# A change to a kernel

A Trainium2 kernel in Tile. Each change is traced through the code before it is run; then its result is given, and at the end why.

## The inputs

From the reference program:

~~~python
D_MODEL = 2048
BATCH = 1
SEQ = 512
DEPTH = 2
DEC_BATCH = 8
DEC_SEQ = 16
PAST_LEN = 512
CHUNK = 64
Q_BLOCK = 128
N_MIXERS = 2
N_SB_LAYERS = (DEPTH + 1) // 2
N_GLA_LAYERS = DEPTH // 2
SB_HEADS = 16
SB_HEAD_DIM = D_MODEL // SB_HEADS
SB_WIDTH = SB_HEADS * SB_HEAD_DIM
GLA_HEADS = 4
GLA_DK = (D_MODEL // 2) // GLA_HEADS
GLA_DV = D_MODEL // GLA_HEADS
GLA_GATE_RANK = 16
GLA_TAU = 16.0
GLA_IN = 2 * GLA_HEADS * GLA_DK + 2 * GLA_HEADS * GLA_DV + GLA_GATE_RANK
EPS = 1e-6
kernel_name = "sb_gla_hybrid_stream_step"
_drawn_inputs = setup_inputs
def setup_inputs(seed: int = 0) -> dict:
    key = jax.random.key(seed)
    ks = jax.random.split(key, 18)
    nrm = lambda k, shape, s: jax.random.normal(k, shape, jnp.float32) * s
    D = D_MODEL
    return {
        "x_prompt": nrm(ks[0], (BATCH, SEQ, D), 1.0),
        "x_sample": nrm(ks[1], (DEC_BATCH, DEC_SEQ, D), 1.0),
        "cache_sb_k": nrm(ks[2], (N_SB_LAYERS, DEC_BATCH, PAST_LEN, SB_HEADS, SB_HEAD_DIM), 1.0),
        "cache_sb_v": nrm(ks[3], (N_SB_LAYERS, DEC_BATCH, PAST_LEN, SB_HEADS, SB_HEAD_DIM), 1.0),
        "state_gla": nrm(ks[4], (N_GLA_LAYERS, DEC_BATCH, GLA_HEADS, GLA_DK, GLA_DV), 1.0),
        "c_prompt": nrm(ks[5], (BATCH, D), 1.0),
        "c_sample": nrm(ks[6], (DEC_BATCH, D), 1.0),
        "w_ada": nrm(ks[7], (DEPTH, D, 3 * D), 0.5 * D ** -0.5),
        "b_ada": nrm(ks[8], (DEPTH, 3 * D), 0.01),
        "norm_g": 1.0 + nrm(ks[9], (DEPTH, D), 0.01),
        "sb_w_in": nrm(ks[10], (N_SB_LAYERS, D, 4 * SB_WIDTH), D ** -0.5),
        "sb_w_out": nrm(ks[11], (N_SB_LAYERS, SB_WIDTH, D), SB_WIDTH ** -0.5),
        "gla_w_in": nrm(ks[12], (N_GLA_LAYERS, D, GLA_IN), D ** -0.5),
        "gla_w_a2": nrm(ks[13], (N_GLA_LAYERS, GLA_GATE_RANK, GLA_HEADS * GLA_DK), GLA_GATE_RANK ** -0.5),
        "gla_b_a": nrm(ks[14], (N_GLA_LAYERS, GLA_HEADS * GLA_DK), 0.1),
        "gla_norm_g": 1.0 + nrm(ks[15], (N_GLA_LAYERS, GLA_HEADS * GLA_DV), 0.01),
        "gla_w_out": nrm(ks[16], (N_GLA_LAYERS, GLA_HEADS * GLA_DV, D), (GLA_HEADS * GLA_DV) ** -0.5),
        "final_norm_g": 1.0 + nrm(ks[17], (D,), 0.01),
    }
def setup_inputs(seed=0):
    import zlib
    import numpy as np
    out = dict(_drawn_inputs(seed))
    spreads = {}
    factors = {'norm_g': 4.673, 'gla_norm_g': 51.159, 'final_norm_g': 31.798, 'gla_b_a': 3.318}
    for name, (base, spread) in spreads.items():
        noise = np.random.default_rng([zlib.crc32(name.encode()), seed]).standard_normal(out[name].shape)
        drawn = base * np.exp(spread * noise) if base else spread * noise
        out[name] = __import__('jax').numpy.asarray(drawn.astype(out[name].dtype))
    for name, factor in factors.items():
        out[name] = (out[name] * factor).astype(out[name].dtype)
    return out
~~~

## The kernel

This version passes the check below. Parts that the changes do not touch are left out, as marked.

~~~python
from contextlib import ExitStack
import concourse.bass as bass
import concourse.tile as tile
from concourse import mybir
from concourse.masks import make_identity
from concourse._compat import with_exitstack
F32 = mybir.dt.float32
F32R = mybir.dt.float32r
U32 = mybir.dt.uint32
BF16 = mybir.dt.bfloat16
AF = mybir.ActivationFunctionType
ALU = mybir.AluOpType
P = 128
D = 2048
KT = D // P
NP = 512
NB = 8
NT = 16
T = NP + NB * NT
NSEQ = NB + 1
# ... lines 21 to 32 left out
NPAIR = HEADS // 2
# ... lines 34 to 36 left out
def hybrid_step_kernel(ctx: ExitStack, tc: tile.TileContext, A: dict, O: list):
# ... lines 38 to 43 left out
    mm, turn_block = nc.tensor.matmul, nc.tensor.transpose
# ... lines 45 to 53 left out
    def block(x):
        pe["now"] += 0.11
        return x
    def load(out, in_):
        nc.sync.dma_start(out=out, in_=in_)
# ... lines 59 to 61 left out
        nc.gpsimd.dma_start(out=out, in_=in_)
    ctx.enter_context(tc.manual_schedule(engines={PE}))
    cp = ctx.enter_context(tc.tile_pool(name="cp", bufs=1))
    hp = ctx.enter_context(tc.tile_pool(name="hp", bufs=1, reuse_waits="tile"))
    wp = ctx.enter_context(tc.tile_pool(name="wp", bufs=3))
    banks = ctx.enter_context(ExitStack())
    dp = ctx.enter_context(tc.tile_pool(name="dp", bufs=1, space=bass.MemoryType.DRAM))
# ... lines 69 to 81 stand in the diff
    nc.gpsimd.memset(mhalf, -0.5)
    cols = cp.tile([P, 120], F32, name="cols")
    sh_t, sc_t = {}, {}
    for n, t in (("sh", sh_t), ("sc", sc_t)):
        t[1] = cp.tile([P, KT, NSEQ], F32, name=f"{n}1")
    gate_d = [dp.tile([NSEQ, D], F32, name=f"gate{i}") for i in range(2)]
    hs = [slice(0, HALF), slice(HALF, T)]
    x1_d = [dp.tile([P, D], F32, name=f"x1_{a}") for a in range(TOK)]
    og_d = [dp.tile([P, 4, T], F32, name=f"og_{h}") for h in range(GH)]
    gq_d, gk_d = ([dp.tile([P, 2, T], F32, name=f"{n}_{h}") for h in range(GH)] for n in ("gq", "gk"))
    gr_d = [dp.tile([P, 4, T], F32, name=f"gr_{h}") for h in range(GH)]
    gv_d = [[dp.tile([T, 512], F32, name=f"gv_{h}_{d}") for d in range(2)] for h in range(GH)]
    alr_d, wa2_d = (dp.tile([96, n], F32, name=name) for name, n in (("alr_d", T), ("wa2_d", GH * 256)))
    q_d, k_d, z_d = ([dp.tile([P, 2, T], F32, name=f"{n}_{p}") for p in range(NPAIR)] for n in ("qd", "kd", "zd"))
    v_d = [dp.tile([T, 256], F32, name=f"vd_{p}") for p in range(NPAIR)]
    h21_d = [dp.tile([P, 8, HALF], F32, name=f"h21_{i}") for i in range(2)]
    def halves(hi, lo, x, e=None):
        nc.scalar.copy(hi, x)
        (e or dve).tensor_tensor(lo, x, hi.bitcast(F32), op=ALU.subtract)
    ring3 = {"n": 0, "pool": None, "tags": ("wh", "wl")}
    def split(x):
        n = ring3["n"] = ring3["n"] + 1
        third = ring3["pool"] is not None and n % 3 == 0
# ... lines 105 to 109 left out
    def wraw(src, a, n):
        r = wp.tile([P, 1024], F32, tag="wr", name="wr", bufs=WR)[:, :a * n]
        load(r.rearrange("p (a n) -> p a n", a=a), src)
# ... lines 113 to 115 left out
    def wpiece(src, a, n):
        return wsplit(wraw(src, a, n), a)
    def ada_mod(pool, ring, i, j0, ns, tag, group, pace=None, close=None):
        w, each = P * ns, 2 // ns
        src = A["w_ada"][i].rearrange("(p kt) (q m) -> p kt q m", kt=KT, q=3)
        acc = None
        for kt in range(0, KT, each * group):
            rs = []
            for k in range(kt, kt + each * group, each):
                r = ring()
                for e in range(each):
                    load(r[:, 4 * w * e:4 * w * e + 4 * w].rearrange("p (q m) -> p q m", q=2),
                         src[:, k + e, 0:2, 256 * j0:256 * j0 + 2 * w])
                rs.append(r.rearrange("p (e q c) -> p e q c", e=each, q=4))
            yield step(pace(group) if pace else 0.5, tiled=True)
            if acc is None:
                acc = bank(tag)
            for m in range(each * group):
                for q in range(4):
                    mm(acc[32 * q:32 * q + 32, :w], cT[:, kt + m, :], by(cT[:, kt + m, :], rs[m // each][:, m % each, q, :]),
# ... lines 136 to 140 left out
        yield step(1.5, tp=1)
        tp = bank("tp")
        for s in range(ns):
            turn_block(tp[:, P * s:P * s + P], block(row[:, P * s:P * s + P]), ident)
# ... lines 145 to 153 left out
    def ada_gate(pool, ring, i, tag, group, cT, halves_=(0, 1)):
        src = A["w_ada"][i].rearrange("(p kt) n -> p kt n", kt=KT)
        for hf in halves_:
            bias = pool.tile([P, 256], F32, tag="ada_bg", name="ada_bg")
            acc = None
            for j in range(4):
                n0 = 2 * D + 1024 * hf + 256 * j
                load(bias[32 * j:32 * j + 32, :], A["b_ada"][i, n0:n0 + 256].partition_broadcast(32))
            for kt in range(0, KT, group):
                rs = []
                for k in range(kt, kt + group):
                    r = ring()
                    load(r, src[:, k, 2 * D + 1024 * hf:2 * D + 1024 * hf + 1024])
                    rs.append(r)
                yield step(0.5, tiled=True)
                if acc is None:
                    acc = bank(tag)
                for m, r in enumerate(rs):
                    for j in range(4):
                        mm(acc[32 * j:32 * j + 32, :256], cT[:, kt + m, :], by(cT[:, kt + m, :], r[:, 256 * j:256 * j + 256]),
# ... lines 174 to 190 left out
    def turned_wide(wide, bc, a):
        tp = bank("tp")
        mm(tp[:, :P], wide, by(wide, ident), start=True, stop=True)
        nc.scalar.copy(bc[:, P * a:P * a + P], tp[:, :P])
    def scaled(t, i, j, xs, bc, c0=0, c1=T):
        w = slice(c0, min(c1, NP))
        for e, x in enumerate(xs):
# ... lines 198 to 200 left out
        if c1 <= NP:
            return
        for e, x in enumerate(xs):
            dve.tensor_tensor(t[:, e, NP:], x[:, NP:], bc[:, NP:], op=ALU.mult)
        ts = t[:, :, NP:].rearrange("p e (b t) -> p e b t", b=NB)
        for o, tab in ((ALU.mult, sc_t[i]), (ALU.add, sh_t[i])):
            dve.tensor_tensor(ts, ts, tab[:, 2 * j:2 * j + 2, 1:].unsqueeze(3).to_broadcast([P, 2, NB, NT]), op=o)
    def slot(n, shape=(P, T), dt=F32R, name="h"):
        return hp.tile(list(shape), dt, tag=f"t{n}", name=name)
    def x_src(a):
        if a < 4:
            return A["x_prompt"][0, P * a:P * a + P, :]
        return A["x_sample"].rearrange("b t d -> (b t) d")
    def step(wait=0.0, tp=0, z=0, tiled=False):
        return wait, tp, z, tiled
    class Side:
# ... lines 217 to 221 left out
        def after(self, wait, what):
            self.due.append((pe["now"] + wait, what))
        def share(self, **bufs):
            self.free = {k: [0.0] * n for k, n in bufs.items()}
        def add(self, gen):
            self.lanes.append([gen, None])
            self.next(self.lanes[-1])
        def next(self, lane):
            what = next(lane[0], None)
            if what is None:
# ... lines 232 to 242 left out
        def tick(self):
            while self.due and self.due[0][0] <= pe["now"]:
                self.due.pop(0)[1]()
# ... lines 246 to 250 left out
                    ran = True
            tiled = [x for x in due if x in self.lanes and x[1][2]]
            if tiled and pe["now"] >= self.tiled_at + self.every:
                for x in tiled:
                    if self.fits(x):
                        self.run(x)
                        ran = True
# ... lines 258 to 266 stand in the diff
    def drive(*gens):
        for g in gens:
            for _ in g:
                side.tick()
    def hs_gemm512(hT, w, n0, evac, mid=None, toks=range(TOK), piece=wpiece, k0=0, nk=KT):
        acc = {a: bank("mm") for a in toks}
        src = w.rearrange("(kt p) n -> p kt n", p=P)
        for pc in range(nk // 2):
            if pc == min(2, nk // 2 - 1) and mid is not None:
# ... lines 276 to 278 left out
            wh, wl = piece(src[:, k0 + 2 * pc:k0 + 2 * pc + 2, n0:n0 + 512], 2, 512)
            for a in toks:
                c = slice(P * a, P * a + P)
                for k2 in range(2):
                    kt = k0 + 2 * pc + k2
                    h, lo = hT[kt]
                    for l, r, first, last in ((h, wh, True, False), (h, wl, False, False), (lo, wh, False, True)):
                        mm(acc[a], l[:, c], by(l[:, c], r[:, k2, :]), start=kt == k0 and first,
# ... lines 287 to 292 left out
    def gate_bc(pool, i, c, bufs=2):
# ... lines 294 to 296 left out
        for b in range(NB):
            load(g[NT * b:NT * b + NT, 1, :], gate_d[i][1 + b, cs].partition_broadcast(NT))
        return g
    class Quarters:
        def __init__(self):
            self.lower, self.upper, self.whole, self.middle = [None] * 8, [None] * 8, [None] * 8, [None] * 8
            self.sums, self.exact, self.owed = [[None] * 8 for _ in range(4)], [None] * 8, []
# ... lines 304 to 310 left out
        def scale(self, i, j, xT, bc, pool=None, pairs_of=None):
            xs = xT[2 * j:2 * j + 2]
            t = pairs_of(j) if pool is None else pool.tile([P, 2, T], F32, tag="mod", name="mod", bufs=2)
# ... lines 314 to 341 left out
        def add_up(self, *a):
            for _ in self.adding(*a):
                pass
            self.settle()
        def settle(self):
            if self.owed:
                (self.owed.pop())()
        def adding(self, j, pool, places):
            (a0, a1), (b0, b1) = [[t[:, c] for c in hs] for t in self.exact[j]]
            for m in range(2):
# ... lines 352 to 360 left out
                nc.scalar.copy(two[:, 0:4:2], x)
                yield
                self.settle()
                self.owed.append(lambda two=two, x=x: dve.tensor_tensor(
# ... lines 365 to 378 left out
    def six(h, w, n0, acc, until, asked, first=0):
        src = w.rearrange("(kt p) n -> p kt n", p=P)
        def piece(j):
            asked()
            return wraw(src[:, 2 * j:2 * j + 2, n0:n0 + 512], 2, 512)
# ... lines 384 to 390 left out
        for m, (j, a) in enumerate(parts):
# ... lines 392 to 401 left out
            for e in range(2):
                hi, lo = h.middle[j] if (a, e) == (2, 0) else h.rows(j + 8 * e, P * a, P)
                for l, r, begun, last in ((hi, wh, True, False), (hi, wl, False, False), (lo, wh, False, True)):
                    mm(acc[a], l, by(l, r[:, e, :]), start=j == 0 and e == 0 and begun,
                       stop=j == 7 and e == 1 and last)
            yield
    def ask_quarter(r, w, n0, i, j):
        src = w.rearrange("(kt p) n -> p kt n", p=P)
        load(r.rearrange("p (k n) -> p k n", k=8), src[:, i:i + 15:2, n0 + P * j:n0 + P * j + P])
        return r
    def by_sevens(h, w, wq, jobs, given=None, sums=None):
# ... lines 413 to 423 left out
        def weights():
            n0 = jobs[0][0]
            nxt = early + [quarter_of(*((wq, "wb", 4) if given else (wp, "wr", WR)), n0, 1, 0)]
            for i, _ in enumerate(jobs):
# ... lines 428 to 430 left out
                own = sums if i == 0 and sums else dve
                own.tensor_tensor(t3, b22, b12, op=ALU.subtract)
                own.tensor_tensor(b12, b12, b11, op=ALU.subtract)
                if own is dve:
                    yield first
                own.tensor_tensor(b11, t3, b11, op=ALU.add)
                if own is not dve:
# ... lines 438 to 440 left out
                own.tensor_tensor(b21, b21, b11, op=ALU.subtract)
# ... lines 442 to 451 left out
        ahead.append(next(coming))
        yield
        def ready():
            while len(ahead) < 3:
                x = next(coming, None)
                if x is None:
                    break
                ahead.append(x)
            return ahead.pop(0)
        def product(acc, acts, start):
            wh, wl = ready()
            for k in range(8):
                hi, lo = acts[k]
                for l, r, first, last in ((wh, hi, True, False), (wh, lo, False, False), (wl, hi, False, True)):
                    mm(acc, l[:, k, :], by(l[:, k, :], r), start=start and k == 0 and first, stop=k == 7 and last,
                       skip_group_check=True)
# ... lines 468 to 471 left out
        for i, (_, done) in enumerate(jobs):
            out = [slot(8 + 2 * (i % 2) + n, dt=F32, name="out") for n in range(2)]
            m1, u = slot(14, (P, HALF), F32, "m1"), slot(15, (P, 2, HALF), F32, "u")
            x = bank("mm")[:, :HALF]
            yield from product(x, quarter["11"], True)
            nc.scalar.copy(m1, x)
            yield
            y = bank("mm")[:, :HALF]
# ... lines 480 to 483 left out
            nc.scalar.copy(out[0][:, hs[0]], x)
# ... lines 485 to 488 left out
            z = bank("mm")[:, :HALF]
# ... lines 490 to 499 left out
    def plain(h, src, parts, upper=None, apart=False):
        todo = [(n0, k0, leave) for n0, leave in parts for k0 in (8, 0)]
        def piece(n):
            if n < len(todo):
                n0, k0, _ = todo[n]
                return wraw(src[:, k0 // 8:k0 // 8 + 15:2, n0:n0 + P], 8, P)
# ... lines 506 to 508 left out
        for n, (n0, k0, leave) in enumerate(todo):
            wh, wl = nxt
            if k0:
                acc = [bank("mm")[:, :HALF] for _ in hs]
            for nt in range(2):
                for k in range(8):
                    hi, lo = h.part(k0 + k, nt)
                    for l, r, first, last in ((wh, hi, True, False), (wh, lo, False, False), (wl, hi, False, True)):
                        mm(acc[nt], l[:, k, :], by(l[:, k, :], r), start=k0 == 8 and k == 0 and first,
# ... lines 518 to 520 left out
                if nt == 0 and raw is not None:
# ... lines 522 to 524 left out
            if upper is not None and n == len(todo) - 2:
                upper()
    def keep_in(d):
        def f(out):
            for hh in range(2):
                store(d[:, hh, :], out[hh])
        return f
    def as_rows(out, leave):
        for g in range(3):
            yield step(3.0 if g == 0 else 0.5, tp=1)
            n = min(2, TOK - 2 * g)
            tp = bank("tp")
            for a in range(n):
                for hh in range(2):
                    c = 256 * a + P * hh
                    t0 = P * (2 * g + a)
                    turn_block(tp[:, c:c + P], block(out[hh][:, t0:t0 + P]), ident)
            leave(g, n, tp[:, :256 * n].rearrange("p (a n) -> p a n", n=256))
    y_t = {}
    def share(g, og, w, leave=None, at=None, first=None):
        src = w.rearrange("(kt p) n -> p kt n", p=P)
        def raw(c, i):
            return wraw(src[:, 4 * g + 2 * i:4 * g + 2 * i + 2, 512 * c:512 * c + 512], 2, 512)
        def products(acc, a, i, w):
            wh, wl = w
            for e in range(2):
                kt = 4 * g + 2 * i + e
                h, lo = (x[:, P * a:P * a + P] for x in og[kt])
                for l, r, first, last in ((h, wh, True, False), (h, wl, False, False), (lo, wh, False, True)):
                    mm(acc, l, by(l, r[:, e, :]), start=i == 0 and e == 0 and first, stop=i == 1 and e == 1 and last)
                yield
        def add(a, c, pt):
            if g:
                dve.tensor_tensor(y_t[a, c], pt, y_t[a, c], op=ALU.add)
            else:
                y_t[a, c] = slot(5 * c + a, (P, 512), F32, "y")
                nc.scalar.copy(y_t[a, c], pt)
        leave = leave or add
        raws = list(first or [raw(0, 0), raw(0, 1)])
        def made():
            return [t.rearrange("p (a n) -> p a n", a=2) for t in split(raws.pop(0))]
        w0, w1 = made(), made()
        for c in range(4):
# ... lines 568 to 570 left out
            if at:
                at(c)
            each = (0, 1, 2) if leave is add or c < 3 else (4, 1, 2, 3, 0)
            for a in each:
                acc = bank("mm")
# ... lines 576 to 580 left out
            if len(each) == 3:
                acc = {a: bank("mm") for a in (3, 4)}
# ... lines 583 to 589 left out
    w_in0 = A["sb_w_in"][0]
# ... lines 591 to 600 left out
    sp = s0_pool.enter_context(tc.tile_pool(name="sp", bufs=1, reuse_waits="tile"))
    with tc.tile_pool(name="st", bufs=1, reuse_waits="tile") as st:
# ... lines 603 to 607 left out
        for a in range(TOK):
# ... lines 609 to 611 left out
            if a == 0:
                load(crow[0:32, :], A["norm_g"].rearrange("l (k d) -> (l k) d", d=P))
                load(crow[32:48, :], A["gla_norm_g"].rearrange("l (k d) -> (l k) d", d=P))
                load(crow[48:56, :], A["gla_b_a"].rearrange("l (k d) -> (l k) d", d=P))
                load(crow[56:120, :], A["b_ada"][:, :2 * D].rearrange("l (k d) -> l k d", d=P))
                load(c9[:, 0, :], A["c_prompt"][0].rearrange("(p kt) -> p kt", kt=KT))
                load(c9[:, 1:, :], A["c_sample"].rearrange("r (p kt) -> p r kt", kt=KT))
# ... lines 619 to 621 left out
        for a in range(TOK):
            ss4 = st.tile([P, 4], F32, tag="ss4", name="ss4", bufs=2)
            for q in range(4):
# ... lines 625 to 627 left out
                tp = bank("mm")
                for s in range(4):
                    turn_block(tp[:, P * s:P * s + P], block(xr[:, P * s:P * s + P]), ident)
                for s in range(4):
                    e = nc.scalar.copy if s == 3 else dve.tensor_copy
# ... lines 633 to 636 left out
            if a == 2:
                tp = bank("tp")
                nc.tensor.transpose(tp[:, :120], crow, ident[:120, :120])
# ... lines 640 to 646 left out
        def ring(tags):
            n = 0
            while True:
                tag = tags[n % len(tags)]
                yield ad_ring() if tag is None else sp.tile([P, 1024], F32, tag=tag, name="ar")
# ... lines 652 to 655 left out
        def ada0():
            for i, (k0, n, r) in enumerate(((0, 1, early), (1, 1, early), (2, 2, early), (4, 2, early), (6, 1, late),
# ... lines 658 to 671 left out
        acc = [bank("mm") for _ in range(5)]
        drive(six(h1, w_in0, 2 * D, acc, lambda j: side.until(lambda: ready.get(j, 1e9) <= pe["now"]),
# ... lines 674 to 684 left out
    with tc.tile_pool(name="wq", bufs=1, reuse_waits="tile") as wq:
        def rows0(out, p, scratch, prompt, sample):
            cs = slice(256 * p, 256 * p + 256)
            def leave(g, n, tp):
                kr = slot(12 + g % 2, (P, 2, 256), F32, "kr")
                dve.tensor_copy(kr[:, :n, :], tp)
                if scratch is not None:
# ... lines 692 to 705 left out
        for p in range(NPAIR):
            jobs += [(D + 256 * p, keep_key(p)), (256 * p, keep_in(q_d[p]))]
            if p >= 2:
                jobs.append((2 * D + 256 * p, keep_value(p)))
# ... lines 710 to 715 left out
        for _ in range(2):
            next(sevens)
        for i in range(5):
            v01 = slot(8 + i, (P, 512), F32, "v01")
            (dve.tensor_copy if i % 2 else nc.scalar.copy)(v01, acc[i])
# ... lines 721 to 730 left out
    share_banks(mm=2, z=2, tp=4)
    side.share(tp=4, z=2)
    og0 = {}
    w_out0 = A["sb_w_out"][0]
    with tc.tile_pool(name="kp", bufs=2, reuse_waits="tile") as kp, \
            tc.tile_pool(name="qp", bufs=2, reuse_waits="tile") as qp, \
            tc.tile_pool(name="at", bufs=2, reuse_waits="tile") as at, \
            tc.tile_pool(name="w3", bufs=1, reuse_waits="tile") as w3:
        ring3["pool"] = w3
        mask_p = at.tile([P, P], F32, name="mask_p", bufs=1)
# ... lines 741 to 743 left out
        mask_n = at.tile([P, NT], F32, name="mask_n", bufs=1)
        nc.gpsimd.memset(mask_n, 0.0)
        later = at.tile([P, 2], F32, name="later", bufs=1)
        nc.gpsimd.memset(later, 1.0)
        for j in range(4):
            q = mask_n[32 * j:32 * j + 32, :]
            nc.gpsimd.affine_select(out=q, in_=q, pattern=[[-1, NT]], base=-NT,
                                    channel_multiplier=1, compare_op=ALU.is_gt, fill=NEG)
            q = later[32 * j:32 * j + 32, :]
            nc.gpsimd.affine_select(out=q[:, 0:1], in_=q[:, 0:1], pattern=[[0, 1]], base=-NT,
                                    channel_multiplier=1, compare_op=ALU.is_ge, fill=0.0)
            nc.gpsimd.affine_select(out=q[:, 1:2], in_=q[:, 1:2], pattern=[[0, 1]], base=NT - 1,
                                    channel_multiplier=-1, compare_op=ALU.is_ge, fill=0.0)
# ... lines 757 to 766 stand in the diff
        for m in range(4):
            nc.gpsimd.memset(a_new[m], 0.0)
        def stick(kind, z, n):
            size = PAST // 2 + NT if kind == "s" else 512
            s1 = at.tile([P, size], F32, tag="s1" + kind, name="s1", bufs=1 if kind == "s" else 2)
            k1 = at.tile([P, size + 1], F32, tag="k1" + kind, name="k1", bufs=1 if kind == "s" else 2)
# ... lines 773 to 780 left out
        def fetch_pair():
# ... lines 782 to 784 left out
            load(q, q_d[p])
# ... lines 786 to 792 left out
        def silu(p):
            for hh in range(2):
                z = z_t[p][:, hh, :]
# ... lines 796 to 798 left out
        def settle():
            while state["free"] and state["out"] < min(through.values()):
                p = state["out"]
                o = pairs.pop(p)[3]
                for hh in range(2):
                    z = z_t[p][:, hh, :]
                    dve.tensor_tensor(z, o[:, hh, :], z, op=ALU.mult)
                    n = 20 + 4 * (p % 3) + 2 * hh
                    og0[2 * p + hh] = slot(n, name="ogh"), slot(n + 1, name="ogl")
                    halves(*og0[2 * p + hh], z)
# ... lines 809 to 819 left out
        def prompt_lane(hh):
            units = [(p, qb) for p in range(NPAIR) for qb in range(4)]
            made = {}
            def scores(u):
# ... lines 824 to 826 left out
                z = bank("z")
                mm(z[:, :n], q[:, hh, qs], by(q[:, hh, qs], k[:, hh, :n]), start=True, stop=True)
# ... lines 829 to 832 left out
            for u, (p, qb) in enumerate(units):
# ... lines 834 to 838 left out
                s1, t0 = made.pop(u)
                yield step(4.0 + 0.7 * qb, tp=1)
                tp = bank("tp")
                for kb in range(qb + 1):
                    c = slice(P * kb, P * kb + P)
                    turn_block(tp[:, c], block(s1[:, c]), ident)
                aT = at.tile([P, 4, P], F32, tag="aTp", name="aT")
                nc.scalar.copy(aT[:, :qb + 1, :], tp[:, :n].rearrange("p (b t) -> p b t", t=P))
                yield step(2.0, tp=1)
                o = bank("tp")
                for kb in range(qb + 1):
                    l = v[:, kb, P * hh:P * hh + P]
                    mm(o[:, :P], l, by(l, aT[:, kb, :]), start=kb == 0, stop=kb == qb)
                nc.scalar.copy(out[:, hh, qs], o[:, :P])
                if qb == 3:
                    through[f"p{hh}"] = p + 1
                    settle()
        def sample_lane():
            units = [(p, m) for p in range(NPAIR) for m in range(4)]
            made, kc_t, vc_t = {}, {}, {}
            def fetch_k(u):
                if u >= len(units):
# ... lines 861 to 881 stand in the diff
                p, m = units[u]
                vc_t[u] = []
                for bi in range(2):
                    t = at.tile([P, 4, 256], F32, tag="vc", name="vc", bufs=4)
# ... lines 886 to 902 stand in the diff
                z = bank("z")
# ... lines 904 to 910 stand in the diff
                    t0 = NP + NT * (2 * m + bi)
                    l = q[:, hh, t0 - NT:t0 + NT]
                    mm(z[32 * j:32 * j + 32, 256:272], l, by(l, k[:, hh, t0:t0 + NT]), start=True, stop=True)
                dve.tensor_tensor(z[:, 256:272], z[:, 256:272], mask_n, op=ALU.add)
                s1, k1 = stick("s", z[:, :272], 272)
                w = at.tile([P, 1], F32, tag="w", name="w")
                dve.stream_shuffle(w, k1[:, 0:1], [(r + 16) % 32 for r in range(32)])
# ... lines 918 to 920 left out
                for bi in range(2):
                    r = slice(64 * bi, 64 * bi + 64)
                    c0 = 32 * m + NT * bi
                    dve.tensor_tensor(an[r, c0:c0 + NT], s1[r, 256:272], k1[r, 257:273], op=ALU.mult)
                made[u] = s1, an, pe["now"]
            def weigh(u):
                s1, an, _ = made[u]
                tp = bank("tp")
                for c in range(2):
                    turn_block(tp[:, P * c:P * c + P], block(s1[:, P * c:P * c + P]), ident)
                turn_block(tp[:, 2 * P:3 * P], block(an), ident)
                nc.scalar.copy(aT_s[:, :3 * P], tp[:, :3 * P])
                made[u] = aT_s
            def mix(u):
                aT, V, v = made.pop(u), vc_t.pop(u), pairs[units[u][0]][2]
                o = bank("tp")
                for kb in range(5):
                    for j in range(4):
                        bi, hh = j // 2, j % 2
                        hc = slice(P * hh, P * hh + P)
                        rhs = V[bi][:, kb, hc] if kb < 4 else v[:, 4, hc]
                        c0 = 32 * j + (P * (kb % 2) + NT * (kb // 2) if kb < 4 else 2 * P + NT)
                        l = aT[:, c0:c0 + 32]
                        mm(o[32 * j:32 * j + 32, :P], l, by(l, rhs), start=kb == 0, stop=kb == 4)
                osb = at.tile([P, P], F32, tag="osb", name="osb")
                dve.tensor_copy(osb, o[:, :P])
                return osb
            def leave(u, osb):
                p, m = units[u]
                out = pairs[p][3]
                tok = slice(NP + 32 * m, NP + 32 * m + 32)
                tp = bank("tp")
                turn_block(tp[:, :P], block(osb), ident)
                for hh in range(2):
                    zv = out[:, hh, tok].rearrange("p (b t) -> p b t", b=2)
                    ov = tp[:, :P].rearrange("p (b h t) -> p h b t", b=2, h=2)[:, hh, :, :NT]
                    dve.tensor_copy(zv, ov)
                if m == 3:
                    through["s"] = p + 1
                    settle()
            fetch_k(0)
            fetch_q(0)
# ... lines 963 to 974 stand in the diff
                    osb = mix(u - 1)
                    yield step(1.2, tp=1)
                    leave(u - 1, osb)
                left = u and u - 1 not in made
                yield from enter(p)
                yield step(1.6, tp=0 if left or not u else 1, z=1, tiled=True)
                scores(u, KTs)
                if m == 3 and p + 1 < NPAIR:
                    fetch_q(p + 1)
                osb = None
                if u and not left:
                    osb = mix(u - 1)
# ... lines 987 to 997 stand in the diff
                    leave(u - 1, osb)
                yield step(max(0.5, made[u][2] + 6.0 - pe["now"]), tp=1)
                weigh(u)
            yield step(2.0, tp=1, tiled=True)
            osb = mix(len(units) - 1)
            yield step(1.2, tp=1)
            leave(len(units) - 1, osb)
        def plain_gate(p):
            z = z_tile(p)
            src = w_in0.rearrange("(kt p) n -> p kt n", p=P)
            def leave(hh):
                return lambda nt, pt: nc.scalar.copy(z[:, hh, hs[nt]], pt)
            yield from plain(h1, src, [(3 * D + 256 * p + P * hh, leave(hh)) for hh in range(2)])
# ... lines 1011 to 1013 left out
        for _ in range(2):
            next(gates[0])
        for _ in range(2):
            fetch_pair()
        for x in (prompt_lane(0), prompt_lane(1), sample_lane()):
            side.add(x)
        drive(*gates)
        state["free"] = True
        settle()
        for g in range(3):
            side.until(lambda: state["out"] >= 2 * g + 2)
            drive(share(g, og0, w_out0))
# ... lines 1026 to 1032 stand in the diff
    s1_pool = ExitStack()
    sp = s1_pool.enter_context(tc.tile_pool(name="sp1", bufs=1, reuse_waits="tile"))
    with tc.tile_pool(name="o0", bufs=1, reuse_waits="tile") as po, ExitStack() as only_d:
        pd = only_d.enter_context(tc.tile_pool(name="od", bufs=1, reuse_waits="tile"))
        ss4 = po.tile([P, TOK, 4], F32, name="ss4")
        t = sp.tile([P, 1280], F32, tag="s2", name="c1")
        xp = [sp.tile([P, 2, T], F32, tag=f"x{n}", name="xp") for n in range(8)]
# ... lines 1040 to 1044 left out
        load(c91[:, 0, :], A["c_prompt"][0].rearrange("(p kt) -> p kt", kt=KT))
        load(c91[:, 1:, :], A["c_sample"].rearrange("r (p kt) -> p r kt", kt=KT))
# ... lines 1047 to 1049 left out
        def last_gate():
            w = A["w_ada"][1].rearrange("(p kt) n -> p kt n", kt=KT)
            rs = []
            def ask():
                k = len(rs)
                if k < KT:
                    rs.append(sp.tile([P, 1024], F32, tag=f"s{3 + k % 4}", name="ar"))
                    load(rs[k], w[:, k, 2 * D + 1024:3 * D])
            for j in range(4):
                n0 = 2 * D + 1024 + 256 * j
                load(bias[32 * j:32 * j + 32, :], A["b_ada"][1, n0:n0 + 256].partition_broadcast(32))
            for _ in range(4):
                ask()
            acc = bank("z")
            for kt in range(0, KT, 2):
# ... lines 1065 to 1067 left out
                for k in (kt, kt + 1):
                    for j in range(4):
                        r = rs[k][:, 256 * j:256 * j + 256]
                        mm(acc[32 * j:32 * j + 32, :256], cT1[:, k, :], by(cT1[:, k, :], r), start=k == 0, stop=k == KT - 1)
# ... lines 1072 to 1080 left out
        def most():
# ... lines 1082 to 1086 left out
            for _ in range(2):
# ... lines 1088 to 1092 left out
        def fetch_x(c):
            cs = slice(512 * c, 512 * c + 512)
            xs = []
            for a in range(TOK):
                xs.append(pd.tile([P, 512], F32, tag="xc", name="xc", bufs=7))
                load(xs[a], x_src(a)[:, cs])
            got[c] = xs, gate_bc(pd, 0, c)
        def turn(a, c, y):
            yield step(6.0, tp=1)
            tp = bank("tp")
            for s in range(4):
                turn_block(tp[:, P * s:P * s + P], block(y[:, P * s:P * s + P]), ident)
            for e in range(2):
                nc.scalar.copy(xp[2 * c + e][:, :, P * a:P * a + P],
# ... lines 1107 to 1136 left out
        def until(j):
            make(j + 1)
            for _ in range((0, 0, 1, 1, 1, 1, 2, 4)[j]):
# ... lines 1140 to 1142 left out
        acc = [bank("mm") for _ in range(5)]
# ... lines 1144 to 1170 left out
        for e in range(2):
            load(r[:, 8 * e:8 * e + 8], src[:, e:e + 15:2, 6144:6160])
# ... lines 1173 to 1176 left out
        low = [bank("tp") for _ in hs]
        for kt in range(KT):
            for nt in range(2):
                for n, x in enumerate(h2.part(kt, nt)):
                    mm(low[nt][:32, :HALF], wa[:, kt, :], by(wa[:, kt, :], x), start=kt == 0 and n == 0,
                       stop=kt == KT - 1 and n == 1)
        def leave_q(hh):
            t = pm.tile([P, T], F32, tag="pl", name="pl")
            def f(nt, pt):
                nc.scalar.copy(t[:, hs[nt]], pt)
                if nt:
                    store(gq_d[0][:, hh, :], t)
            return f
        queries = plain(h2, src, [(P * hh, leave_q(hh)) for hh in range(2)], apart=True)
# ... lines 1191 to 1200 left out
        for nt in range(2):
            x = low[nt][:32, :HALF]
            nc.scalar.copy(alr[0:32, nt, :], x)
            nc.scalar.copy(alr[64:96, nt, :], x)
# ... lines 1205 to 1232 left out
        for _ in queries:
# ... lines 1234 to 1237 left out
        for _ in adds:
# ... lines 1239 to 1245 left out
        for n in range(6):
            load(r[16 * n:16 * n + 16, :], A["gla_w_a2"][0])
        nc.scalar.copy(wa2, r)
# ... lines 1249 to 1255 left out
    share_banks(mm=2, z=1, tp=5)
    side.share(tp=5)
    IT = 1.0 / 16.0
    w_out1 = A["gla_w_out"][0]
# ... lines 1260 to 1263 left out
    with tc.tile_pool(name="gl", bufs=1, reuse_waits="tile") as gl:
        came = {"plain": False, "last": False, "of": 0, "when": 0.0}
        def keep(dst, hh):
            t = []
            def leave(nt, pt):
                if nt == 0:
                    t.append(gl.tile([P, T], F32, tag="pl", name="pl", bufs=2))
                    came["last"] = dst is gk_d[3] and hh == 1
                nc.scalar.copy(t[0][:, hs[nt]], pt)
                if nt:
                    nc.scalar.dma_start(out=dst[:, hh, :], in_=t[0])
                    for h in range(1, GH):
                        if hh and dst is gk_d[h]:
                            came.update(of=h, when=pe["now"])
            return leave
        others = plain(h2, src, [(n0 + P * hh, keep(dst, hh)) for h in range(1, GH)
                                 for n0, dst in ((256 * h, gq_d[h]), (NK + 256 * h, gk_d[h])) for hh in range(2)],
                       lambda: came.update(plain=True))
        for _ in range(2):
# ... lines 1283 to 1288 left out
        t = mask_g[1].rearrange("p (b t) -> p b t", b=NB)
        nc.gpsimd.affine_select(out=t, in_=t, pattern=[[-NT, NB], [0, NT]], base=0,
# ... lines 1291 to 1293 left out
        nc.gpsimd.memset(reset[:, :NP].rearrange("p (c t) -> p c t", t=P)[:, :, 0:1], 0.0)
        nc.gpsimd.memset(reset[:, NP:].rearrange("p (c t) -> p c t", t=NT)[:, :, 0:1], 0.0)
# ... lines 1296 to 1302 left out
        def mm3(out, l, r, start, stop):
            for n, (a, b) in enumerate(((0, 0), (0, 1), (1, 0))):
# ... lines 1305 to 1345 left out
        came.update(shares=0, rows=0, at=0.0)
# ... lines 1347 to 1403 left out
        def prompt_lane():
# ... lines 1405 to 1444 left out
            for u, (h, c) in enumerate(units):
# ... lines 1446 to 1450 left out
                q, k, e1, el, ed, _ = ready[h]
# ... lines 1452 to 1509 left out
        for _ in range(S0):
# ... lines 1511 to 1515 left out
        def sample_lane():
# ... lines 1517 to 1525 left out
            for h in range(GH):
# ... lines 1527 to 1529 left out
                q, k, _, _, _, es = ready[h]
# ... lines 1531 to 1543 left out
                        x = gl.tile([P, 256], F32R, tag="kc", name="kc", bufs=1)
# ... lines 1545 to 1565 left out
                for n in range(4):
# ... lines 1567 to 1571 left out
                    for m in range(4):
                        l = qz[e][:, dt, 32 * m:32 * m + 32]
                        mm(o[32 * m:32 * m + 32, :], l, by(l, states[group[m]][0]), start=False, stop=n == 3,
                           skip_group_check=True)
# ... lines 1576 to 1625 left out
        with tc.tile_pool(name="w4", bufs=1, reuse_waits="tile") as w4:
# ... lines 1627 to 1637 left out
    share_banks(mm=8)
    with tc.tile_pool(name="o1", bufs=1, reuse_waits="tile") as po:
# ... lines 1640 to 1642 left out
        for kt in range(10, 16):
# ... lines 1644 to 1649 left out
        def fetch_x1(c):
# ... lines 1651 to 1653 left out
            for a in range(TOK):
                xs.append(po.tile([P, 512], F32, tag="xc", name="x1", bufs=8))
# ... lines 1656 to 1724 left out
~~~

## The check

Each version is built for the chip and then run in the instruction-level simulator with its race detector on. The run must end, and the outputs must be finite and agree with the reference within bounds. A version can fail by a data race, a semaphore race, a deadlock, NaN or inf, wrong values, a read of memory that it has not written, or a refusal by the build. The simulator fills memory that was never written with NaN and refuses most reads of bytes that still belong to an earlier tile. Tile gives a tile its slot at its first write; tiles of one tag take their slots in the order in which the code first writes them, while other ready work may be reordered; a deadlock over slots is found when the kernel is built.

## Change 1, to the kernel above

~~~diff
--- before.py
+++ after.py
@@ -69,13 +69,22 @@
     l0 = ExitStack()
     ad = l0.enter_context(tc.tile_pool(name="ad", bufs=1, reuse_waits="tile"))
     psum = {}
-    def share_banks(**bufs):
+    def share_banks(spare="mm", **bufs):
         banks.close()
         psum["pool"] = banks.enter_context(tc.tile_pool(name="ps", bufs=1, space=PS))
         psum["bufs"] = bufs
+        psum["spare"], psum["at"] = spare, {}
     def bank(tag):
-        return psum["pool"].tile([P, 512], F32, tag=tag, name=f"ps_{tag}", bufs=psum["bufs"][tag])
-    share_banks(mm=5, z=1, tp=2)
+        t = psum["at"][tag] = psum["pool"].tile([P, 512], F32, tag=tag, name=f"ps_{tag}", bufs=psum["bufs"][tag])
+        return t
+    def keep_on(out=None, n=72):
+        if psum["spare"] == "z":
+            out = psum["at"].get("z")
+        if out is None:
+            out = bank(psum["spare"])
+        mm(out[:, 384:384 + n], ident, ident[:, :n], start=False, stop=False, skip_group_check=True)
+        return out
+    share_banks(spare="z", mm=5, z=1, tp=2)
     ident = cp.tile([P, P], F32, name="ident")
     make_identity(nc, ident)
     mhalf = cp.tile([P, TOK], F32, name="mhalf")
@@ -258,9 +267,11 @@
                         self.tiled_at = pe["now"]
             return ran
         def until(self, done):
+            out = None
             while not done():
                 if not self.tick():
                     pe["now"] += 0.2
+                    out = keep_on(out)
         def finish(self):
             self.until(lambda: not self.lanes and not self.due)
     side = Side()
@@ -757,10 +768,8 @@
         zero_c = at.tile([P, 1], F32, name="zero_c", bufs=1)
         nc.gpsimd.memset(zero_c, 0.0)
         zeros = zero_c.to_broadcast([P, 512])
-        q_two = at.tile([P, 2, NB, 32], F32, name="q_two", bufs=1)
-        q_one = at.tile([P, NB, 3 * NT], F32, name="q_one", bufs=1)
-        for t in (q_two, q_one):
-            nc.gpsimd.memset(t, 0.0)
+        q_one = at.tile([P, 2, NB, 3 * NT], F32, name="q_one", bufs=1)
+        nc.gpsimd.memset(q_one, 0.0)
         aT_s = at.tile([P, 3 * P + NT], F32, name="aT_s", bufs=1)
         nc.gpsimd.memset(aT_s[:, 3 * P:], 0.0)
         a_new = [at.tile([P, P], F32, name=f"a_new{m}", bufs=1) for m in range(4)]
@@ -861,21 +870,12 @@
                     return
                 p, m = units[u]
                 for bi in range(2):
-                    src = A["cache_sb_k"][0, 2 * m + bi]
-                    t = kp.tile([P, 8, 64], F32, tag="kb", name="kb")
-                    for g in range(2):
-                        load(t[64 * g:64 * g + 64],
-                             src[:, 2 * p, 64 * g:64 * g + 64].rearrange("(q b) d -> q b d", b=8))
-                    kc = kp.tile([P, 4, P], F32, tag="kc", name="kc")
-                    load(kc, src[:, 2 * p + 1, :].rearrange("(c p) d -> p c d", p=P))
-                    kc_t[u, bi] = t, kc
+                    src = A["cache_sb_k"][0, 2 * m + bi].rearrange("(c p) h d -> p c (h d)", p=P)
+                    kc = kc_t[u, bi] = kp.tile([P, 4, 256], F32, tag="kc", name="kc")
+                    load(kc, src[:, :, 256 * p:256 * p + 256])
             def fetch_q(p):
-                for n in range(8):
-                    g, c, s = n // 4, n // 2 % 2, n % 2
-                    d0 = 64 * g + 32 * c
-                    load(q_two[64 * g + 32 * s:64 * g + 32 * s + 32, c, :, NT * s:NT * s + NT],
-                         q_d[p][d0:d0 + 32, 0, NP:].rearrange("d (b t) -> d b t", b=NB))
-                load(q_one[:, :, NT:2 * NT], q_d[p][:, 1, NP:].rearrange("d (b t) -> d b t", b=NB))
+                for hh in range(2):
+                    load(q_one[:, hh, :, NT:2 * NT], q_d[p][:, hh, NP:].rearrange("d (b t) -> d b t", b=NB))
             def fetch_v(u):
                 if u >= len(units):
                     return
@@ -886,17 +886,16 @@
                     src = A["cache_sb_v"][0, 2 * m + bi].rearrange("(c p) h d -> p c (h d)", p=P)
                     load(t, src[:, :, 256 * p:256 * p + 256])
                     vc_t[u].append(t)
-            def by_blocks(kb):
-                kt = at.tile([P, 2, 256], F32, tag="kt", name="kt")
-                dve.transpose(kt.rearrange("p c (j b) -> p b c j", b=8), kb.rearrange("p b (c i) -> p b c i", c=2))
-                return kt
             def turned(kc):
-                tp = bank("tp")
-                for c in range(4):
-                    turn_block(tp[:, P * c:P * c + P], block(kc[:, c, :]), ident)
-                kt = at.tile([P, 2, 256], F32, tag="kn", name="kn")
-                nc.scalar.copy(kt, tp.rearrange("p (s n) -> p s n", s=2))
-                return kt
+                KTs = []
+                for hh in range(2):
+                    tp = bank("tp")
+                    for c in range(4):
+                        turn_block(tp[:, P * c:P * c + P], block(kc[:, c, P * hh:P * hh + P]), ident)
+                    kt = at.tile([P, 2, 256], F32, tag="kt", name="kt", bufs=4)
+                    (nc.scalar.copy if hh else dve.tensor_copy)(kt, tp.rearrange("p (s n) -> p s n", s=2))
+                    KTs.append(kt)
+                return KTs
             def scores(u, KTs):
                 p, m = units[u]
                 q, k = pairs[p][:2]
@@ -904,7 +903,7 @@
                 for n in range(2):
                     for j in range(4):
                         bi, hh = j // 2, j % 2
-                        l = q_one[:, 2 * m + bi, NT - NT * n:3 * NT - NT * n] if hh else q_two[:, n, 2 * m + bi, :]
+                        l = q_one[:, hh, 2 * m + bi, NT - NT * n:3 * NT - NT * n]
                         mm(z[32 * j:32 * j + 32, :256], l, by(l, KTs[j][:, n]), start=n == 0, stop=n == 1)
                 for j in range(4):
                     bi, hh = j // 2, j % 2
@@ -963,12 +962,10 @@
             fetch_v(0)
             KTs = []
             yield step(4.0)
-            yield step(0.5, tp=2)
             for bi in range(2):
-                kb, kc = kc_t.pop((0, bi))
-                KTs += [by_blocks(kb), turned(kc)]
+                yield step(0.5, tp=2)
+                KTs += turned(kc_t.pop((0, bi)))
             fetch_k(1)
-            yield step(3.5)
             for u, (p, m) in enumerate(units):
                 if u and m == 0 and p not in pairs:
                     yield step(2.0, tp=1, tiled=True)
@@ -987,11 +984,9 @@
                 fetch_v(u + 1)
                 KTs = []
                 if u + 1 < len(units):
-                    came = [kc_t.pop((u + 1, bi)) for bi in range(2)]
-                    KTs = [by_blocks(kb) for kb, _ in came]
-                    for bi, (_, kc) in enumerate(came):
-                        yield step(0.5, tp=1)
-                        KTs.insert(2 * bi + 1, turned(kc))
+                    for bi in range(2):
+                        yield step(0.5, tp=2)
+                        KTs += turned(kc_t.pop((u + 1, bi)))
                     fetch_k(u + 2)
                 if osb is not None:
                     yield step(0.3, tp=1)
@@ -1026,7 +1021,7 @@
         first = [wraw(w_out0.rearrange("(kt p) n -> p kt n", p=P)[:, n:n + 2, :512], 2, 512) for n in (12, 14)]
         side.finish()
         ring3["pool"] = None
-    share_banks(mm=5, z=1, tp=2)
+    share_banks(spare="z", mm=5, z=1, tp=2)
     side.share(tp=2, z=1)
     w_in1 = A["gla_w_in"][0]
     src = w_in1.rearrange("(kt p) n -> p kt n", p=P)
~~~

### Trace

1. The hunks in order.
- Hunk 1: `share_banks` gains `spare`; `bank` records the newest tile of each tag in `psum["at"]`; new `keep_on` issues a matmul into columns 384:456 of a PSUM tile; the first phase gets `spare="z"`.
- Hunk 2: `Side.until` calls `keep_on(out)` on each idle tick.
- Hunk 3: `q_two` goes; `q_one` becomes `[P, 2, NB, 48]`, zeroed whole.
- Hunk 4: `fetch_k` loads one `kc` `[P, 4, 256]` per batch, tag "kc" of `kp`; tag "kb" goes; `fetch_q` loads both heads into `q_one[:, hh, :, 16:32]`.
- Hunk 5: `by_blocks` goes; `turned` takes two "tp" banks and two "kt" tiles, `bufs=4`; tag "kn" goes.
- Hunk 6: `scores` takes `l` from `q_one[:, hh, ...]` for both heads.
- Hunk 7: prologue of `sample_lane`; `step(3.5)` goes.
- Hunk 8: the same in the loop, `step(0.5, tp=2)` per batch.
- Hunk 9: the third phase gets `spare="z"`.

2. The operands of `keep_on`. `mm(out[:, 384:384 + n], ident, ident[:, :n], start=False, stop=False, skip_group_check=True)`: stationary 128 × 128 fp32, moving 128 × 72, output 128 partitions × 72 fp32, bytes 1536 to 1824 of one bank. `make_identity(nc, ident)` writes `ident` before any call. The Trainium skill, page "PSUM — Partial Sum Buffer", states that a matmul without the first flag adds where the written-bit is set, overwrites where it is clear, and clears nothing. So the instruction changes only columns 384:456 and cannot break an accumulation group in other columns. It matters only where another instruction uses those columns of the same tile.

3. Phases with `spare="mm"` (`mm=2, z=2, tp=4`, `mm=2, z=1, tp=5` and `mm=8`). The first idle tick of an `until` takes `bank("mm")`, and later ticks reuse `out`. That tile is never read, so its release depends only on its last matmul. Can it close a cycle over two slots? `drive(*gates)` and `drive(share(...))` run their generators to the end before `side.until`, so their accumulators have all accessors issued. The printed attention lanes take only "z" and "tp". One spare tile is live per call, and the next "mm" tile is first written after its last write in TensorE order. Content added onto stale data stays in a tile nobody reads. The GLA lanes' bank tags are left out.

4. First phase, `spare="z"`, one z slot, five "mm" tiles held by `acc`. `out = psum["at"].get("z")` is fetched anew on every call. If no z tile exists yet, `bank("z")` makes one, and the next z tile follows it in write order. Does a write to an old tile deadlock the single slot? It is always the newest tile in code order, and the next tile's first write is later in the code, so the release only moves later on the same engine. In `ada_mod`, `acc = bank(tag)` is followed by the matmuls with no yield between, so `keep_on` never sees an unwritten tile. Do columns collide? `ada_mod` writes `acc[..., :w]` with `w = P * ns`; `each = 2 // ns` requires ns of 1 or 2, so w is at most 256. `ada_gate` writes `:256`. Both stay below 384. The lines that evacuate `acc` are left out.

5. Third phase. `last_gate` has `acc = bank("z")` and writes `acc[32 * j:32 * j + 32, :256]`, again below 384. Lines 1065 to 1067 may hold a yield between `bank("z")` and the first matmul; a `keep_on` there would be the tile's first write, and `start=k == 0` then clears the bits of each quadrant before accumulating. A `keep_on` beside an evacuation of the same bank is a two-engine pair inside one tile, which Tile serialises by bank. The sum in columns 0:256 is untouched either way.

6. Key layout. `src` is `[128, 4, 2048]` with token `c * 128 + p`; columns `256 * p:256 * p + 256` hold heads 2p and 2p + 1. At p = 7 that is 1792:2048, in range. `turned` transposes `kc[:, c, 128 * hh:128 * hh + 128]` to `tp[:, 128 * c:128 * c + 128]`, filling all 512 columns, so `kt[:, s, n]` is token `256 * s + n` with d on partitions. The copy reads only written columns, PSUM to SBUF in fp32, legal on VectorE and ScalarE. `KTs` is ordered (bi 0, hh 0), (0, 1), (1, 0), (1, 1), matching `bi, hh = j // 2, j % 2`.

7. Scores. For n = 0, `l` is columns 16:48 of `q_one`: queries, then zeros. For n = 1 it is 0:32: zeros, then queries. Rows 0:16 of each quadrant get tokens 0:256 and rows 16:32 get tokens 256:512. Was head 0 in the same token order before? The old path put token `q * 8 + b`, with q = 32s + j, at column `j * 8 + b` of half s, which is token `256 * s + column`, with half s in rows `16 * s`. The two layouts agree, so `stick`, `weigh` and `mix` receive the same arrangement. The zero columns come from `nc.gpsimd.memset(q_one, 0.0)`, and `fetch_q(0)` precedes `scores(0, KTs)`. `fetch_q(p + 1)` follows `scores` at m = 3 and rewrites the same named tile, an ordinary tracked dependency.

8. Slots. Tag "kc" has 2 slots: `fetch_k(0)` fills both, both are transposed, then `fetch_k(1)` refills. In the loop `fetch_k(u + 2)` follows both `turned` calls for u + 1. At u = 30 it returns early; at u = 31 nothing is turned. Tag "kt" has 4 slots: the four tiles of unit u are last read in `scores(u)`, which precedes the transposes for u + 1 on TensorE. Tag "tp" has 4 slots: each `turned` takes two, each evacuated by the copy issued right after its transposes, and those copies wait only on earlier scores. Prompt-lane and `mix` banks are also evacuated within their step. No cycle forms.

9. Space per partition. Pool `kp` before: kb 2 × 2048 + kc 2 × 2048 = 8192 bytes; after: 2 × 4096 = 8192. Pool `at` before: kt and kn 2 × 2048 each = 8192; after: 4 × 2048 = 8192. Queries before: 2048 + 1536 = 3584; after: 2 × 8 × 48 × 4 = 3072. The total shrinks by 512 bytes.

10. Removed waits. `step(3.5)` and the changed `tp` counts feed only the Python pacing in `Side`; no semaphore goes with them. Could `tp=2` never fit? The prologue already asked for `tp=2` against `side.share(tp=4, z=2)`, and four entries cover it.

11. Weighing. The rewritten key path gives the same scores, with slots and space that close. The riskiest new access is the `start=False` matmul into a live z accumulator or a fresh spare tile. It is closed by `out[:, 384:384 + n]` lying above the 256 columns that the printed accumulators use, and by `start=False` clearing no bits. What remains open lies in unprinted lines: an evacuation wider than 384 columns, or GLA lanes holding both "mm" slots during an idle tick. The printed lines show no fault, so the forecast is a pass.

Verdict before the run: it passes the check (chance of passing: 66 in 100).

### Result

The version read memory that it had not written, or went out of bounds.

~~~text
RuntimeError: Attempt to read data for psum tensor ps_mm_24607 (id: 1056) accessed memory that's potentially conflicting with
  - ps_mm_24559 (line 78, id: 1052)
~~~

## Trying a fix

The message refuses a read through ps_mm_24607, because its bytes conflict with ps_mm_24559, the tile made at line 78 inside bank. The added line that reads PSUM is the matmul in keep_on. When out is None it takes bank(psum["spare"]), then writes columns 384:456 with start=False. Nothing has cleared the written-bits there, so where an earlier tile set them this first matmul adds onto that tile's bytes, even though nobody reads the sum. A tile newly taken may use start=True; on a live z accumulator it would clear partial sums' bits. So the repair belongs in keep_on. The same slip is likely in last_gate: its z tile is recorded before a likely yield in left-out lines, so its bank call moves beside its first matmul.

~~~diff
--- before.py
+++ after.py
@@ -81,7 +81,8 @@
         if psum["spare"] == "z":
             out = psum["at"].get("z")
-        if out is None:
+        fresh = out is None
+        if fresh:
             out = bank(psum["spare"])
-        mm(out[:, 384:384 + n], ident, ident[:, :n], start=False, stop=False, skip_group_check=True)
+        mm(out[:, 384:384 + n], ident, ident[:, :n], start=fresh, stop=False, skip_group_check=True)
         return out
     share_banks(spare="z", mm=5, z=1, tp=2)
@@ -1056,9 +1057,11 @@
             for _ in range(4):
                 ask()
-            acc = bank("z")
+            acc = None
             for kt in range(0, KT, 2):
                 while busy["of"] < (6, 8, 10, 11, 12, 14, 14, 14)[kt // 2]:
                     yield step(0.5)
                 yield step(0.5, tiled=True)
+                if acc is None:
+                    acc = bank("z")
                 for k in (kt, kt + 1):
                     for j in range(4):
~~~

A fresh spare tile now begins with a matmul that clears the bits and overwrites, so nothing old is read; later ones add to the tile's own columns. An existing z tile still gets start=False, after its owner's first matmuls cleared its quadrants. No tile or byte is added by design. The risk is a left-out use of acc before the loop's matmuls in last_gate, or a second fault in the new key path; both weigh less than the match with the message. Chance of passing: 82 in 100.

The patched version passed the check.

The run confirms that the refused read is gone and nothing else fails; the patched version was not run on a chip. It cures the fault. The refused tile has the tag "mm", so the `keep_on` hunk is the one that answers the message. The context of the `last_gate` hunk shows the yields between `bank("z")` and the first matmul; whether a `keep_on` falls there rests on left-out lines, and no run tested that hunk alone. "The added line that reads PSUM" is false: the copy in `turned` reads "tp" banks too. Nor need an existing z tile have an owner: `keep_on` may have taken it.

## Why change 1 failed

The skill page on PSUM gives the first half of the rule: a matmul without the first flag adds where the written-bit is set. The check gives the second: most reads of bytes that still belong to an earlier tile are refused. Before the change, the printed accumulators of `six`, `plain` and `share` opened with a starting matmul, so their later adds met their own bytes.

The bits stay with the bank, and `share` fills all 512 columns of its "mm" tiles, so it likely set those of 384:456.

No printed line reads the spare tile, so only the checker objects. The page quotes AWS calling such a group undefined, but measures a plain add. On a chip: not run.

The trace in hindsight. Step 3 reached the place and closed it wrongly: "Content added onto stale data stays in a tile nobody reads." It assumed that the add is not itself a read. Step 2 had cited add-where-set, the check states that most reads of an earlier tile's bytes are refused, and `share` accumulates 512 columns of an "mm" tile.

Step 2's "It matters only where another instruction uses those columns of the same tile" is false, because the slot's previous tile matters too. Step 11 closed a "fresh spare tile" with the 256-column bound, which covers only the printed accumulators that may be a z tile in the phases with `spare="z"`. Its statements that the printed accumulators use 256 columns and that the printed lines show no fault are also false, as `share` shows.

Steps 4 and 5 treated a `keep_on` as the first write of a fresh z tile as safe, but with `start=False` it carries the same risk. The patched version uses `start=True` where `keep_on` takes the tile itself, and moves the `bank("z")` of `last_gate` next to its matmuls. Whether step 5's case occurs rests on left-out lines. The counts in steps 2, 8 and 9 hold.

To carry over. When a change adds a matmul with `start=False`, check whether, since the PSUM tile was taken, its columns have been written or a starting matmul has cleared the written-bits of its bank and quadrants. If neither has happened and an earlier use of the bank left the bits of those columns set, it reads the earlier tile's bytes even when its result is never used.
